# A change to a kernel

A Trainium2 kernel in raw Bass. Each change is traced through the code before it is run; then its result is given, and at the end why.

## The inputs

From the reference program:

~~~python
D_MODEL = 1024
BATCH = 1
SEQ = 512
DEPTH = 1
CTX_LEN = 256
GRID_W = 64
ROPE_BASE = 10000.0
NORM_EPS = 1e-6
DA_HEADS = 4
DA_QK_DIM = 64
DA_V_DIM = 2 * DA_QK_DIM
DA_WIDTH = DA_HEADS * DA_V_DIM
Q_BLOCK = 128
GLA_HEADS = 4
GLA_K_DIM = 64
GLA_V_DIM = 128
GLA_WIDTH = GLA_HEADS * GLA_V_DIM
GLA_GATE_RANK = 16
GLA_GATE_TAU = 16.0
GLA_CHUNK = 64
MIX_WIDTH = DA_WIDTH + GLA_WIDTH
IN_PROJ_SIZES = (DA_HEADS * 2 * DA_QK_DIM, DA_HEADS * 2 * DA_QK_DIM, DA_WIDTH,
                 GLA_HEADS * GLA_K_DIM, GLA_HEADS * GLA_K_DIM, GLA_WIDTH, GLA_WIDTH,
                 GLA_GATE_RANK, GLA_GATE_RANK)
IN_PROJ_DIM = sum(IN_PROJ_SIZES)
N_GROUPS = 4
EXPERTS_PER_GROUP = 8
N_EXPERTS = N_GROUPS * EXPERTS_PER_GROUP
TOP_K = 2
EXPERT_HIDDEN = 512
DISPATCH_BLOCK = 128
DEPTH_2 = 2
D_FF = 2816
FFN_RES_SCALE = 0.5
A_HEADS = 8
A_HEAD_DIM = 64
A_PATTERNS = ((128, 1), (512, 4), (2048, 16))
A_BLOCK = 128
B_HEADS = 4
B_HEAD_DIM = 128
B_CONV = 4
B_CHUNK = 64
C_GROUPS = 4
def setup_inputs(seed=0):
    out = dict(first_inputs(seed))
    for name, value in second_inputs(seed + 1).items():
        if name != "x":
            out[name + "_2"] = value
    return out
def setup_inputs(seed=0):
    import zlib
    import numpy as np
    out = dict(_drawn_inputs(seed))
    spreads = {}
    factors = {'norm_mix_g': 3.892,
     'da_lambda': 6.947,
     'da_subln_g': 36.155,
     'gla_gate_b': 3.247,
     'gla_norm_g': 8.0,
     'router_group_b': 44.168,
     'router_expert_b': 29.824,
     'odd_conv_b_2': 3.826,
     'odd_d_skip_2': 9.578,
     'norm_ffn_g': 8.0}
    for name, (base, spread) in spreads.items():
        noise = np.random.default_rng([zlib.crc32(name.encode()), seed]).standard_normal(out[name].shape)
        drawn = base * np.exp(spread * noise) if base else spread * noise
        out[name] = jnp.asarray(drawn.astype(out[name].dtype))
    for name, factor in factors.items():
        out[name] = (out[name] * factor).astype(out[name].dtype)
    return out
~~~

## The kernel

This version passes the check below. Parts that the changes do not touch are left out, as marked.

~~~python
from contextlib import ExitStack
import numpy as np
import concourse.bass as bass
from concourse import mybir
from concourse.alu_op_type import AluOpType as ALU
F32 = mybir.dt.float32
F32R = mybir.dt.float32r
I32 = mybir.dt.int32
U32 = mybir.dt.uint32
ACT = mybir.ActivationFunctionType
AX = mybir.AxisListType
P = 128
BANK = 512
EPS = 1e-6
D = 1024
KD = D // P
SEQ = 512
CTX = 256
NT = SEQ // P
NC = CTX // P
ALL = NT + NC
CHUNK = 64
NEG = -1e30
RES = 0.5
class Stage(ExitStack):
# ... lines 26 to 28 left out
    def sb(self, name, shape, dt=F32, side=None):
        return self.enter_context(self.nc.sbuf_tensor(f"{self.name}_{name}", shape, dt, side=side))
    def sem(self, name):
        sem = self.enter_context(self.nc.semaphore(f"{self.name}_{name}"))
        self.sems.append(sem.num)
        return sem
    def block(self):
        return self.enter_context(self.nc.Block())
    def __exit__(self, *error):
        done = super().__exit__(*error)
# ... lines 39 to 49 left out
    def link(ins):
        count[0] += 1
        ins.then_inc(sem, 1)
        eng.wait_ge(sem, count[0])
    return link
def constants():
    p = np.arange(P)[:, None]
    f = np.arange(P)[None, :]
    same = (p // CHUNK) == (f // CHUNK)
    parts = {
# ... lines 60 to 74 left out
    parts["half_incl"] = np.where(j <= i, 0.0, NEG)
    parts["half_strict"] = np.where(j < i, 0.0, NEG)
    parts["iota"] = np.broadcast_to(np.arange(64.0)[None, :], (P, 64))
# ... lines 78 to 83 left out
        blocks.append(np.where(times > 0, np.log(np.maximum(times, 1)), NEG))
    parts["windows"] = np.concatenate(blocks, axis=1)
    tok = np.arange(SEQ)
    pos = np.stack([tok // 64, tok % 64], axis=-1).astype(np.float32)
    inv = np.power(np.float32(10000.0), -np.arange(16, dtype=np.float32) / np.float32(16))
# ... lines 89 to 94 stand in the diff
        at[name] = (cols, a.shape[1])
        cols += a.shape[1]
        data.append(a)
    return np.concatenate(data, axis=1), at
CONST_DATA, CONST_AT = constants()
RESIDENT = min(CONST_AT[name][0] for name in ("windows", "rope"))
class Core:
    def __init__(self, nc, args, es):
# ... lines 103 to 105 left out
        self.gains = es.enter_context(nc.sbuf_tensor("norm_gain_cols", [P, 2 * 6 * KD], F32))
        self.rs = es.enter_context(nc.sbuf_tensor("x_inverse_rms", [P, NT], F32))
        self.ps = es.enter_context(nc.psum_tensor("psum_banks", [P, 8, BANK], F32))
# ... lines 109 to 112 left out
    def c(self, name):
        at, n = CONST_AT[name]
        assert at + n <= RESIDENT
        return self.table[:, at:at + n]
    def late_constant(self, stack, name):
        at, n = CONST_AT[name]
        to = stack.enter_context(self.nc.sbuf_tensor(f"const_{name}", [P, n], F32))
        return to[:], (to[:], self.a["const_table"][:, at:at + n])
    def norm_gain(self, layer, n):
        at = (layer * 6 + n) * KD
# ... lines 123 to 128 left out
        block = s.block()
        @block.sync
        def _(sp):
            for dst, src in loads:
                sp.dma_start(dst, src, allow_slow_non_contiguous=True).then_inc(loaded, 16)
            sp.wait_ge(loaded, 16 * len(loads))
MOD_COLS = 2 * D
MOD_BLOCKS = MOD_COLS // BANK
MOD_GROUPS = 6 * D // MOD_COLS
MOD_RING = 8
STRIP = 32
def entry(k, mod_rows, h):
    nc, a = k.nc, k.a
    with Stage(nc, "entry") as s:
        cond, act = s.sb("cond", [P, 2, KD]), s.sb("act", [P, 2, KD])
        bias = s.sb("bias", [P, MOD_GROUPS, BANK])
        first, rest = s.sb("first", [P, BANK]), s.sb("rest", [P, MOD_GROUPS - 1, BANK])
        cols = s.sb("cols", [P, MOD_BLOCKS, P])
# ... lines 147 to 156 left out
        turned, high_ok, whole_ok, low_ok = (s.sem(n) for n in ("turned", "high_ok", "whole_ok", "low_ok"))
        block = s.block()
        wv = a["w_ada"][0].rearrange("(p k) n -> p k n", k=KD)
        rows = [ctx[:, t, :] for t in range(NC)] + [k.x[:, t, :] for t in range(NT)]
# ... lines 161 to 167 left out
        def scale(r, i):
# ... lines 169 to 186 left out
        def _(pe):
# ... lines 188 to 201 left out
                last = nc.tensor.transpose(k.ps[:, 3, c * P:(c + 1) * P], first[:, c * P:(c + 1) * P], k.c("ident"))
            last.then_inc(cols_mm, 1)
            pe.wait_ge(xn_v, ALL // 2)
            pe.wait_ge(xn_s, ALL // 2)
# ... lines 206 to 209 left out
                    last = nc.tensor.transpose(k.ps[:, 4 + n % TURN_BANKS, t * P:(t + 1) * P], xn[:, at + t, i * P:(i + 1) * P], k.c("ident"))
# ... lines 211 to 213 left out
        def _(eng):
# ... lines 215 to 235 left out
            for n, (r, i, at, tiles) in enumerate(jobs):
                eng.wait_ge(turned, n + 1)
                to = h.high[:, i, at * P:(at + tiles) * P]
                nc.scalar.activation(to, k.ps[:, 4 + n % TURN_BANKS, 0:tiles * P], ACT.Identity, bias=shift(r, i),
                                     scale=scale(r, i)).then_inc(high_ok, 1)
# ... lines 241 to 282 left out
        block = s.block()
# ... lines 284 to 320 left out
def turn(k, name, jobs, tiles, ahead=()):
    nc = k.nc
    cols = tiles * P
    split = isinstance(jobs[0][1], Split)
    with Stage(nc, name) as s:
        turned, out_v, out_s = s.sem("turned"), s.sem("out_v"), s.sem("out_s")
# ... lines 327 to 329 left out
        block = s.block()
        @block.sync
        def _(sp):
            load_ahead(sp, ahead, ahead_in)
# ... lines 334 to 343 left out
                    last = nc.tensor.transpose(k.ps[:, i % 8, t * P:(t + 1) * P], src, k.c("ident"))
# ... lines 345 to 378 left out
CHUNK_COLS = 256
class Conv:
    def __init__(self, taps, bias, at, tiles, view=lambda x: x):
        self.taps, self.bias, self.at, self.tiles, self.view = taps, bias, at, tiles, view
# ... lines 383 to 386 left out
def first_chunk(raw, w_dram, first=0):
    return [(raw[:], w_dram.rearrange("(k p) n -> p k n", p=P)[:, :, first:first + CHUNK_COLS])]
def project(k, name, x, w_dram, parts, raw=None, k_tiles=KD, also=(), apart=0):
# ... lines 390 to 393 left out
    with Stage(nc, name) as s:
# ... lines 395 to 407 left out
        block = s.block()
# ... lines 409 to 468 left out
        def run(eng, odd, split, convolve):
            free = free_s if odd else free_v
            split(0, 0, None)
            for part in walk:
                U = len(part.units)
# ... lines 474 to 501 left out
        def _(eng):
# ... lines 503 to 507 left out
            def convolve(part, c, u):
# ... lines 509 to 515 left out
                nc.scalar.activation(part.dest(c, part.units[u]), part.conv.view(acc[:, u, :]), ACT.Silu,
                                     bias=part.conv.shift(tile)).then_inc(silu_ok, 1)
# ... lines 518 to 537 left out
def by_tokens(dst, at=0):
    return lambda c, unit: dst[:, unit[1], bass.ds(c * CHUNK_COLS + at, CHUNK_COLS)]
def token_units(tiles):
    return [("tokens", t) for t in range(tiles)]
def by_features(dst):
    per = CHUNK_COLS // P
# ... lines 544 to 546 left out
DA_H, DA_QK, DA_V = 4, 64, 128
GLA_H, GLA_K, GLA_V, RANK = 4, 64, 128, 16
GLA_QK = GLA_H * GLA_K
TAU = 16.0
KEYS = SEQ + CTX
N_CH = KEYS // CHUNK
CTX_CH = CTX // CHUNK
# ... lines 554 to 563 left out
        for half, (u, w) in enumerate(((x1, x2), (x2, x1))):
# ... lines 565 to 567 left out
        for half, op in enumerate((ALU.subtract, ALU.add)):
            ops.tensor_tensor(xv[:, :, :, half, :], scratch(a, half), scratch(b, half), op).then_inc(turned, 1)
def gates(k, h, w_in, w2, gate_b, g, rotated, table):
    nc = k.nc
    first = 3 * 512 + 2 * GLA_QK + 2 * 512
    with Stage(nc, "gates") as s:
# ... lines 574 to 581 left out
        tiles = list(enumerate(rotated))
        turns = [(s.sb(f"rope_a{n}", [P, 2, 512]), s.sb(f"rope_b{n}", [P, 2, 512]),
                  s.sem(f"rope_products{n}"), s.sem(f"rope_ok{n}")) for n in range(2)]
        block = s.block()
        @block.gpsimd
        def _(pool):
            rope(k, pool, nc.gpsimd, table, tiles[0:2], *turns[0])
        @block.sync
        def _(sp):
            sp.wait_ge(cleared, 2)
            sp.dma_start(raw[:, :, 0:2 * RANK],
                         w_in.rearrange("(k p) n -> p k n", p=P)[:, :, first:first + 2 * RANK]).then_inc(w_in_sem, 16)
            for d in range(2):
                cols = slice(d * GLA_QK, (d + 1) * GLA_QK)
                sp.dma_start(w2b[d * RANK:(d + 1) * RANK, cols], w2[d]).then_inc(w_in_sem, 16)
                sp.dma_start(w2b[2 * RANK:2 * RANK + 1, cols], gate_b[d:d + 1, :]).then_inc(w_in_sem, 16)
# ... lines 598 to 626 left out
        def _(eng):
            eng.wait_ge(w_in_sem, 80)
            nc.scalar.activation(w.high[:], raw[:], ACT.Copy).then_inc(w_high, 1)
            for t in range(ALL):
                eng.wait_ge(zmm, t + 1)
                nc.scalar.activation(g[:, t, :], k.ps[:, 2 + t, :], ACT.Copy).then_inc(zc, 1)
            eng.wait_ge(nab, ALL)
            nc.scalar.activation(na[:], na[:], ACT.Exp).then_inc(exped, 1)
            eng.wait_ge(exped, 1)
            nc.scalar.activation(na[:], na[:], ACT.Ln, bias=1.0).then_inc(lg, 1)
def gla_prepare(k, d, pair, g, qk_t, q_dec, k_inv, k_end_t, decay):
    nc = k.nc
    tri = k.c("tri_bwd" if d else "tri_fwd")
    end = 0 if d else CHUNK - 1
    with Stage(nc, f"gla_prep{d}{pair}") as s:
# ... lines 642 to 645 left out
        block = s.block()
# ... lines 647 to 649 left out
        def _(pe):
            for t in range(ALL):
                at = 0 if t < NC else 1
                col = (t - (NC if at else 0)) * P
# ... lines 654 to 658 left out
        def _(eng):
            eng.wait_ge(mm, 1)
            nc.scalar.activation(b[:, 0:CTX], k.ps[:, 0, 0:CTX], ACT.Copy, scale=1.0 / TAU).then_inc(bc, 1)
            nc.scalar.activation(b[:, CTX:KEYS], k.ps[:, 1, 0:SEQ], ACT.Copy, scale=1.0 / TAU).then_inc(bc, 1)
            eng.wait_ge(bc, 2)
            nc.scalar.activation(e_q[:], b[:, CTX:KEYS], ACT.Exp).then_inc(ee, 1)
            nc.scalar.activation(e_k[:], b[:, CTX:KEYS], ACT.Exp, scale=-1.0).then_inc(ee, 1)
            nc.scalar.activation(decay.unsqueeze(2), ends, ACT.Exp).then_inc(ee, 1)
            eng.wait_ge(dd, 1)
            nc.scalar.activation(diff[:], diff[:], ACT.Exp).then_inc(ee, 1)
        @block.vector
        def _(v):
# ... lines 671 to 676 left out
            nc.vector.tensor_tensor(k_inv, qk_t[:, 2 + pair, CTX:KEYS], e_k[:], ALU.mult).then_inc(out, 1)
            v.wait_ge(ee, 4)
            nc.vector.tensor_tensor(k_end_t, qk_t[:, 2 + pair, :], diff[:], ALU.mult).then_inc(out, 1)
def gla_states(k, d, k_end, vals, decay, states):
    nc = k.nc
    order = scan_order(d)
    with Stage(nc, f"gla_state{d}") as s:
        mm, chain = s.sem("mm"), s.sem("chain")
        cleared = s.sem("cleared")
        block = s.block()
        @block.tensor
        def _(pe):
            for n, c in enumerate(order[:-1]):
                t, half = divmod(c, 2)
# ... lines 691 to 701 left out
        def _(v):
            for pair in range(2):
                nc.vector.memset(states[pair][:, 0, :], 0.0).then_inc(chain, 1)
            for n, c in enumerate(order[:-1]):
                v.wait_ge(mm, n + 1)
                v.wait_ge(chain, 2 * n + 2)
                for pair in range(2):
                    nc.vector.scalar_tensor_tensor(out=states[pair][:, n + 1, :], in0=states[pair][:, n, :],
                                                   scalar=decay[pair][:, c:c + 1], in1=k.ps[:, n % 8, pair * P:(pair + 1) * P],
                                                   op0=ALU.mult, op1=ALU.add).then_inc(chain, 1)
def scan_order(d):
# ... lines 713 to 769 stand in the diff
                eng.wait_ge(used, 2 * t + 2)
                first = 4 + 2 * (t % 2)
                nc.scalar.activation(out(t).rearrange("p (h b n) -> p b h n", b=2, h=2),
                                     k.ps[:, first:first + 2, 0:2 * P].rearrange("p b (h n) -> p b h n", h=2),
# ... lines 774 to 780 stand in the diff
    with Stage(nc, "diff_attn") as s:
        p = s.sb("p", [P, 2, 2, KEYS])
# ... lines 783 to 789 stand in the diff
        small, lam_ok, lam_exp = s.sem("small"), s.sem("lam_sums"), s.sem("lam_exp")
        score, biased, soft = s.sem("score"), s.sem("bias"), s.sem("soft")
        comb, turned, a_in, pv, outc = s.sem("combined"), s.sem("turned"), s.sem("a_t_in"), s.sem("pv"), s.sem("out")
        block = s.block()
        @block.gpsimd
        def _(pool):
            nc.gpsimd.memset(zeros[:], 0.0).then_inc(zeros_ok, 1)
        @block.sync
        def _(sp):
            groups = zeroed.rearrange("(g t p) d -> g p t d", p=P, t=3)
            sp.wait_ge(zeros_ok, 1)
# ... lines 801 to 861 stand in the diff
            for i in range(2):
                link(nc.vector.tensor_tensor(prod[:, i, :], lam_rows[:, 2 * i, :], lam_rows[:, 2 * i + 1, :], ALU.mult))
            for i in range(2):
                nc.vector.tensor_reduce(lam[:, i:i + 1], prod[:, i, :], AX.X, ALU.add).then_inc(lam_ok, 1)
            v.wait_ge(lam_exp, 1)
            link(nc.vector.tensor_tensor(lam[:, 0:1], lam[:, 3:4], lam[:, 2:3], ALU.subtract))
            link(nc.vector.tensor_scalar(lam[:, 0:1], lam[:, 0:1], lambda_init, None, ALU.subtract))
            def maxima(u):
# ... lines 870 to 893 stand in the diff
def norm_heads(k, name, x, groups, width, mult=None, eps=EPS):
    nc = k.nc
    with Stage(nc, name) as s:
        sq = s.sb("sq", [P, groups, width])
        ss, rs = s.sb("ss", [P, groups]), s.sb("rs", [P, groups])
        squared, chain, root = s.sem("squared"), s.sem("chain"), s.sem("root")
        block = s.block()
        @block.scalar
        def _(eng):
            nc.scalar.activation(sq[:], x, ACT.Square).then_inc(squared, 1)
            eng.wait_ge(chain, 2)
            nc.scalar.activation(rs[:], ss[:], ACT.Sqrt).then_inc(root, 1)
# ... lines 906 to 919 left out
        done = s.sem("done")
        block = s.block()
        @block.scalar
        def _(eng):
            for x in parts:
                nc.scalar.activation(x, x, ACT.Silu).then_inc(done, 1)
# ... lines 926 to 929 left out
        block = s.block()
        @block.vector
        def _(v):
            link = in_order(v, chain)
            factor = gain.unsqueeze(1).to_broadcast([P, NT, D])
            link(nc.vector.tensor_tensor(y, y, factor, ALU.mult))
            link(nc.vector.tensor_tensor(k.x[:], k.x[:], y, ALU.add))
def first_mixer(k, es, mod_rows):
    nc, a = k.nc, k.a
    w_in = a["w_in"][0]
    q_dec = [[None] * 2 for _ in range(2)]
    outer = es.enter_context(ExitStack())
    def sb(stack, name, shape):
        return stack.enter_context(nc.sbuf_tensor(name, shape, F32))
    with ExitStack() as st:
        h_t = split_sb(st, nc, "h_t", [P, KD, KEYS], side="right")
        entry(k, mod_rows, h_t)
        tok = sb(outer, "tok", [P, ALL, 5 * 512])
# ... lines 948 to 959 stand in the diff
    gla_v = tok[:, :, 3 * 512:4 * 512]
    with ExitStack() as st:
        q_t, k_t = sb(st, "q_t", [P, DA_H, SEQ]), sb(st, "k_t", [P, DA_H, KEYS])
# ... lines 963 to 969 stand in the diff
                       k.expert_rows)
    with ExitStack() as st:
        q_dec, k_inv, k_end, states, decay = ([], [], [], [], [])
        for d in range(2):
            q_dec.append([sb(st, f"q_dec{d}{i}", [P, SEQ]) for i in range(2)])
            k_inv.append([sb(st, f"k_inv{d}{i}", [P, SEQ]) for i in range(2)])
            states.append([sb(st, f"states{d}{i}", [P, N_CH, GLA_V]) for i in range(2)])
        for d in range(2):
            with ExitStack() as st2:
                k_end = [sb(st2, f"k_end{d}{i}", [P, ALL, P]) for i in range(2)]
                decay = [sb(st2, f"decay{d}{i}", [P, N_CH]) for i in range(2)]
                k_end_t = [sb(st2, f"k_end_t{d}{i}", [P, KEYS]) for i in range(2)]
                for i in range(2):
                    gla_prepare(k, d, i, g, qk_t, q_dec[d][i][:], k_inv[d][i][:], k_end_t[i][:], decay[i][:])
# ... lines 984 to 990 stand in the diff
               [(y[:, :, 512:1024], gate_r)])
    with ExitStack() as st:
        y_t = split_sb(st, nc, "mix_t", [P, KD, SEQ])
        raw = sb(st, "w_out_chunk", [P, KD, CHUNK_COLS])
        proj = tok[:, 0:NT, 0:D]
# ... lines 996 to 1010 left out
        done = s.sem("done")
        block = s.block()
        @block.vector
        def _(v):
            for scale, gain in pairs:
                nc.vector.scalar_tensor_tensor(out=scale, in0=scale, scalar=1.0, in1=gain, op0=ALU.add,
                                               op1=ALU.mult).then_inc(done, 1)
# ... lines 1018 to 1020 left out
        done = s.sem("done")
        block = s.block()
        @block.vector
        def _(v):
            nc.vector.tensor_scalar(x, x, factor, None, ALU.mult).then_inc(done, 1)
GROUPS, PER_GROUP = 4, 8
N_E = GROUPS * PER_GROUP
TOP = 2
HID = 512
ROWS = 64
# ... lines 1031 to 1033 left out
PIECES = 3
HT = HID // P
def narrow_projection(k, name, h, w_rows, bias, n, out):
    nc = k.nc
    with Stage(nc, name) as s:
# ... lines 1039 to 1041 left out
        mm, lt_ok, turned = s.sem("mm"), s.sem("biased"), s.sem("turned")
        block = s.block()
# ... lines 1044 to 1051 left out
                last = nc.tensor.transpose(k.ps[:, 1, t * n:(t + 1) * n], lt[:, t * P:(t + 1) * P], k.c("ident")[0:n, 0:n])
            last.then_inc(turned, 1)
        @block.scalar
        def _(eng):
            nc.scalar.activation(w.high[:], w_rows[:], ACT.Copy).then_inc(w_high, 1)
        @block.vector
        def _(v):
# ... lines 1059 to 1061 left out
            nc.vector.tensor_scalar(lt[:], k.ps[0:n, 0, :], bias, None, ALU.add).then_inc(lt_ok, 1)
            v.wait_ge(turned, 1)
            nc.vector.tensor_copy(out, k.ps[:, 1, 0:NT * n].rearrange("p (t n) -> p t n", t=NT))
def route(k, logits, weights, dest, block_e):
    nc = k.nc
    with Stage(nc, "route") as s:
# ... lines 1068 to 1076 left out
        both, pos = small("both", NT, N_E), small("pos", NT, N_E)
# ... lines 1078 to 1082 left out
        first = s.sb("first", [P, N_E])
# ... lines 1084 to 1089 left out
        block = s.block()
        @block.scalar
        def _(eng):
            eng.wait_ge(ready, 1)
            nc.scalar.activation(ge[:], ge[:], ACT.Exp).then_inc(exps, 1)
            eng.wait_ge(ready, 2)
            nc.scalar.activation(top[1][:], top[1][:], ACT.Exp).then_inc(exps, 1)
        @block.tensor
        def _(pe):
            pe.wait_ge(both_ok, 1)
            rhs = both[:].rearrange("p t e -> p (t e)")
            nc.tensor.matmul(k.ps[:, 0, 0:NT * N_E], k.c("before"), rhs, start=True, stop=True)
            nc.tensor.matmul(k.ps[:, 1, 0:NT * N_E], k.c("ones"), rhs, start=True, stop=True).then_inc(mm, 1)
# ... lines 1103 to 1175 left out
        block = s.block()
# ... lines 1177 to 1188 left out
        block = s.block()
        @block.gpsimd
        def _(pool):
            for n in range(NT * TOP):
                pool.indirect_dma_start(out=rows[:, n, :], out_offset=None, in_=table,
                                        in_offset=bass.IndirectOffsetOnAxis(ap=dest[:, n:n + 1], axis=0)).then_inc(loaded, 16)
            pool.wait_ge(loaded, 16 * NT * TOP)
# ... lines 1196 to 1198 left out
    w, rows = weights[n % PIECES], (KD, KD, HT)[n % PIECES]
# ... lines 1200 to 1203 left out
        block = s.block()
        @block.sync
        def _(sp):
            for n in range(2):
                piece_load(sp, ring, n, (0, 1), weights, k.experts_in)
def experts(k, name, start, units, block_e, table, ring, weights):
    nc = k.nc
    R = 4
# ... lines 1212 to 1217 left out
    with Stage(nc, name) as s:
# ... lines 1219 to 1226 left out
        block = s.block()
# ... lines 1228 to 1230 left out
        def _(sp):
# ... lines 1232 to 1238 left out
            with if_used(sp):
                load_x(0)
                load_x(1)
                for u in range(units):
                    pair = pair_of(u)
                    for part in range(PIECES):
# ... lines 1245 to 1247 left out
                        if n >= R:
                            used = (n - R) // PIECES + 1
# ... lines 1250 to 1272 left out
                    last = nc.tensor.transpose(k.ps[:, q // 4, (q % 4) * P:(q % 4 + 1) * P], x[:, u % 2, q::KD], k.c("ident"))
# ... lines 1274 to 1299 left out
                        last = nc.tensor.transpose(k.ps[:, 4, c * P:(c + 1) * P], hh[:, c::HT], k.c("ident"))
# ... lines 1301 to 1355 left out
        row0, both, scaled, added = s.sem("row0"), s.sem("both"), s.sem("gated"), s.sem("added")
        squares, mean, root, inverse, x_ok = (s.sem(n) for n in ("squares", "mean", "root", "inverse", "x_ok"))
        block = s.block()
# ... lines 1359 to 1409 left out
        block = s.block()
        @block.vector
        def _(v):
            link = in_order(v, chain)
            link(nc.vector.tensor_tensor(x, x, gain.unsqueeze(1).to_broadcast([P, NT, D]), ALU.mult))
            if shift is not None:
                link(nc.vector.tensor_tensor(x, x, shift.unsqueeze(1).to_broadcast([P, NT, D]), ALU.add))
def everywhere(row):
    return row.to_broadcast([P, row.shape[1]])
def first_experts(k, es, mod_rows):
    nc, a = k.nc, k.a
    table = k.expert_rows
    def sb(stack, name, shape, dt=F32):
        return stack.enter_context(nc.sbuf_tensor(name, shape, dt))
    outer = es.enter_context(ExitStack())
# ... lines 1425 to 1432 left out
        rows = sb(st, "mod_rows2", [P, 3, D])
# ... lines 1434 to 1457 left out
        rows = sb(st, "expert_rows_sb", [P, NT * TOP, D])
# ... lines 1459 to 1471 left out
        buf = s.sb("rows", [P, P])
        loaded, turned, done = s.sem("loaded"), s.sem("turned"), s.sem("done")
        block = s.block()
        @block.sync
        def _(sp):
            at = 0
            for src, dst in rows:
                sp.dma_start(buf[at:at + dst.shape[1], :], src).then_inc(loaded, 16)
                at += dst.shape[1]
        @block.tensor
        def _(pe):
            pe.wait_ge(loaded, 16 * len(rows))
            nc.tensor.transpose(k.ps[:, 0, 0:total], buf[0:total, :], k.c("ident")[0:total, 0:total]).then_inc(turned, 1)
        @block.vector
        def _(v):
            v.wait_ge(turned, 1)
            at = 0
            for _, dst in rows:
                nc.vector.tensor_copy(dst, k.ps[:, 0, at:at + dst.shape[1]]).then_inc(done, 1)
                at += dst.shape[1]
class Seam:
    def __init__(self, k, s, rows, ready, factor, gain, next_gain, u, junk, part, xn, stats):
        self.k, self.rows, self.ready, self.factor = k, rows, ready, factor
# ... lines 1495 to 1501 left out
        self.turned, self.high_ok, self.low_ok = s.sem("turned"), s.sem("high_ok"), s.sem("low_ok")
    def moment(self, x, t):
        at = (NT if x else 0) + t
        return self.stats[:, at:at + 1]
    def banks(self, t):
        return self.k.ps[:, 2 * t:2 * t + 2, :].rearrange("p b (i n) -> p (b i) n", n=P)
# ... lines 1508 to 1516 left out
                last = nc.tensor.transpose(self.banks(t)[:, i, :], self.xn[:, t % 2, i * P:(i + 1) * P], self.k.c("ident"))
# ... lines 1518 to 1652 left out
        block = s.block()
# ... lines 1654 to 1779 left out
        def _(pool):
            seam.pool(pool)
def features_to_tokens(k, name, sources, dst):
    n = len(sources)
    per = min(4, n)
# ... lines 1785 to 1790 left out
        scaled_v, scaled_s, turned = s.sem("scaled_v"), s.sem("scaled_s"), s.sem("turned")
        high_ok, low_ok = s.sem("high_ok"), s.sem("low_ok")
        ahead_in = s.sem("ahead_in")
        block = s.block()
        @block.sync
        def _(sp):
            load_ahead(sp, ahead, ahead_in)
# ... lines 1798 to 1802 left out
                    last = nc.tensor.transpose(k.ps[:, i, t * P:(t + 1) * P], xn[:, t, i * P:(i + 1) * P], k.c("ident"))
# ... lines 1804 to 1806 left out
        def _(eng):
            for t in range(1, NT, 2):
                nc.scalar.activation(xn[:, t, :], k.x[:, t, :], ACT.Copy, scale=k.rs[:, t:t + 1]).then_inc(scaled_s, 1)
            for i in range(KD):
                eng.wait_ge(turned, i + 1)
                nc.scalar.activation(u.high[:, i, :], k.ps[:, i, :], ACT.Copy, scale=gain[:, i:i + 1]).then_inc(high_ok, 1)
# ... lines 1813 to 1825 left out
        block = s.block()
        @block.sync
        def _(sp):
            load_ahead(sp, ahead, ahead_in)
        @block.tensor
        def _(pe):
            seam.tensor(pe)
        @block.scalar
        def _(eng):
            seam.scalar(eng)
        @block.vector
        def _(v):
            seam.vector(v)
        @block.gpsimd
        def _(pool):
            seam.pool(pool)
# ... lines 1842 to 1851 left out
def ffn(k, name, layer, which, raw, u, next_gain=None, ahead=((), ()), out=None):
    gain = k.a["norm_w_2"][layer][4 * which + 1:4 * which + 2]
    with ExitStack() as st:
        st.enter_context(k.nc.sbuf_tensor(f"{name}_before_hidden", [P, 40], F32))
# ... lines 1856 to 1861 left out
        negated, exped, logged, done = s.sem("negated"), s.sem("exped"), s.sem("logged"), s.sem("done")
        block = s.block()
        @block.vector
        def _(v):
            nc.vector.scalar_tensor_tensor(out=na[:], in0=x, scalar=-1.0, in1=x, op0=ALU.mult, op1=ALU.min).then_inc(negated, 1)
            v.wait_ge(logged, 1)
            nc.vector.scalar_tensor_tensor(out=out, in0=x, scalar=0.0, in1=na[:], op0=ALU.max, op1=ALU.add).then_inc(done, 1)
        @block.scalar
        def _(eng):
            eng.wait_ge(negated, 1)
            nc.scalar.activation(na[:], na[:], ACT.Exp).then_inc(exped, 1)
            eng.wait_ge(exped, 1)
            nc.scalar.activation(na[:], na[:], ACT.Ln, bias=1.0).then_inc(logged, 1)
# ... lines 1875 to 1878 left out
    scale = WIN_D ** -0.5
    pairs = WIN_H // 2
    units = [(pair, t) for pair in range(pairs) for t in range(NT - 1, -1, -1)]
    U = len(units)
    with Stage(nc, "windows") as s:
        sc, p, pt = s.sb("scores", [P, 3, 2, SEQ]), s.sb("p", [P, 2, 2, SEQ]), s.sb("p_t", [P, 2, 2, SEQ])
        heads = s.sb("heads", [P, NT, 2 * pairs * WIN_D])
        mx, den = s.sb("mx", [P, U, 2]), s.sb("den", [P, U, 2])
        score, masked, biased, soft = s.sem("score"), s.sem("masked"), s.sem("bias"), s.sem("soft")
        inverse, turned, pt_in = s.sem("inverse"), s.sem("turned"), s.sem("pt_in")
        pv, out_ok = s.sem("pv"), s.sem("out_ok")
        final, high_ok, low_ok = s.sem("final"), s.sem("high_ok"), s.sem("low_ok")
        block = s.block()
# ... lines 1892 to 1913 left out
                        last = nc.tensor.transpose(k.ps[:, 4 + hh, q * P:(q + 1) * P], p[:, u % 2, hh, q * P:(q + 1) * P], k.c("ident"))
# ... lines 1915 to 1938 left out
                    last = nc.tensor.transpose(k.ps[:, pair, t * P:(t + 1) * P], heads[:, t, pair * P:(pair + 1) * P], k.c("ident"))
# ... lines 1940 to 2015 left out
        lg, lnr, last = s.sb("log_gates", [P, 2, BLOCKS]), s.sb("lnr", [P, 2, BLOCKS]), s.sb("last", [P, BLOCKS])
        beta_log, g, cum, ebias, tmp = (s.sb(x, [P, BLOCKS]) for x in ("beta_log", "g", "cum", "ebias", "tmp"))
        w_high, w_low, mm, lt_ok, turned, squared, summed = (s.sem(x) for x in (
            "w_high", "w_low", "mm", "lt_ok", "turned", "squared", "summed"))
        picked, negated, exped, logged, chain, ss_ok, lnr_ok = (s.sem(x) for x in (
            "picked", "negated", "exped", "logged", "chain", "ss_ok", "lnr_ok"))
        alog_ok, g_ok, sums_mm, steps, outs, masked = (s.sem(x) for x in ("alog_ok", "g_ok", "sums_mm", "steps", "outs", "masked"))
        block = s.block()
# ... lines 2024 to 2128 left out
        def _(v):
            link = in_order(v, chain)
            v.wait_ge(mm, 1)
            link(nc.vector.tensor_copy(cum, k.ps[:, 0, 0:n]))
            link(nc.vector.tensor_copy(last, k.ps[:, 1, 0:n]))
            nc.vector.tensor_tensor(rest, last, cum, ALU.subtract).then_inc(sub, 1)
        @block.scalar
        def _(eng):
            eng.wait_ge(chain, 1)
            nc.scalar.activation(exps, cum, ACT.Exp).then_inc(done, 1)
            nc.scalar.activation(ends, k.ps[:, 2:4, 0:n], ACT.Exp).then_inc(done, 1)
            eng.wait_ge(sub, 1)
            nc.scalar.activation(rest, rest, ACT.Exp).then_inc(done, 1)
# ... lines 2142 to 2149 left out
        def own(hp):
            return slice(hp * CHUNK, (hp + 1) * CHUNK)
# ... lines 2152 to 2215 left out
        def _(pe):
            for n, (side, g) in enumerate(jobs):
                for b in range(4):
                    c, hh = divmod(g * 4 + b, 2)
                    last = nc.tensor.transpose(k.ps[:, n, b * P:(b + 1) * P], pair_columns(qkv, 2 + 2 * side + hh, c), k.c("ident"))
                last.then_inc(turned, 1)
# ... lines 2222 to 2251 left out
        def own(hp):
            return slice(hp * CHUNK, (hp + 1) * CHUNK)
# ... lines 2254 to 2322 left out
        def own(hp):
            return slice(hp * CHUNK, (hp + 1) * CHUNK)
# ... lines 2325 to 2340 left out
        def _(v):
            for g in range(4):
                v.wait_ge(u_mm, g + 1)
                nc.vector.tensor_copy(u[:, g * 4:(g + 1) * 4, :].rearrange("p b n -> p (b n)"), k.ps[:, g, :]).then_inc(u_ok, 1)
        @block.scalar
        def _(eng):
            for g in range(2):
                eng.wait_ge(w_mm, g + 1)
                for hp in range(2):
                    nc.scalar.activation(w_t[:, hp, g * 8:(g + 1) * 8, :].rearrange("p b n -> p (b n)"), k.ps[:, 4 + 2 * g + hp, :], ACT.Copy).then_inc(w_ok, 1)
# ... lines 2351 to 2359 left out
        def own(hp):
            return slice(hp * CHUNK, (hp + 1) * CHUNK)
# ... lines 2362 to 2406 left out
        def _(eng):
            nc.scalar.activation(z_t[:], z_t[:], ACT.Silu).then_inc(silu_ok, 1)
            for c in range(chunks):
                eng.wait_ge(o_mm, c + 1)
                nc.scalar.activation(out[:, 2 * c:2 * c + 2, :], pairs(2 + c % 2), ACT.Copy).then_inc(o_ok, 1)
# ... lines 2412 to 2422 left out
        def _(sp):
            load_ahead(sp, ahead, ahead_in)
        @block.tensor
        def _(pe):
            for n, (hh, part) in enumerate(jobs):
                for c in range(4):
                    last = nc.tensor.transpose(k.ps[:, n, c * P:(c + 1) * P], o[:, 2 * (part * 4 + c) + hh, :], k.c("ident"))
                last.then_inc(turned, 1)
# ... lines 2431 to 2446 left out
        def _(eng):
            for n in range(4):
                eng.wait_ge(gated, 2 * n + 2)
                nc.scalar.activation(part_of(mix.high, n), part_of(whole, n), ACT.Copy).then_inc(high_ok, 1)
# ... lines 2451 to 2455 left out
        def _(v):
            link = in_order(v, chain)
            for step in steps:
                link(step(k.nc.vector))
# ... lines 2460 to 2464 left out
        def _(eng):
            k.nc.scalar.activation(x, x, func).then_inc(done, 1)
# ... lines 2467 to 2472 left out
        def sb(stack, name, shape):
            return stack.enter_context(nc.sbuf_tensor(f"even_{name}", shape, F32))
# ... lines 2475 to 2681 left out
        def sb(stack, name, shape):
            return stack.enter_context(nc.sbuf_tensor(f"odd_{name}", shape, F32))
# ... lines 2684 to 2783 left out
~~~

## The check

Each version is built for the chip and then run in the instruction-level simulator with its race detector on. The run must end, and the outputs must be finite and agree with the reference within bounds. A version can fail by a data race, a semaphore race, a deadlock, NaN or inf, wrong values, a read of memory that it has not written, or a refusal by the build. The simulator fills memory that was never written with NaN and refuses most reads of bytes that still belong to an earlier tile. The race detector takes semaphore waits and drains, with what follows from them, as order. Queue order serves between TensorE's matmuls and transposes, except in the row-tile case below; on another engine it does not order a compute instruction's write after an earlier compute instruction's read, whatever the distance. It also counts as data races, when nothing orders them, two engines on one PSUM bank and 32-partition quadrant, reads included; two matmuls from different row tiles of one tiling mode into one bank and quadrant; and two Pool instructions in which different Q7 cores both read or both write the same 16 partitions, the cores being counted from each operand's start partition. A wait on an engine's compute instruction covers its earlier compute instructions. Most reads of SBUF or PSUM bytes last written under another tensor's name are refused, padding included.

## Change 1, to the kernel above

~~~diff
--- before.py
+++ after.py
@@ -89,6 +89,8 @@
     ang = (pos[:, :, None] * inv).astype(np.float32).reshape(SEQ, 32)
     rope = np.concatenate([np.cos(ang), np.sin(ang)], axis=1)
     parts["rope"] = rope.reshape(NT, P, 64).transpose(1, 0, 2).reshape(P, NT * 64)
+    parts["half_fwd"] = j <= i
+    parts["half_bwd"] = j >= i
     at, cols, data = {}, 0, []
     for name, a in parts.items():
         a = np.ascontiguousarray(a, dtype=np.float32)
@@ -713,57 +715,67 @@
     if d == 0:
         return list(range(N_CH))
     return list(range(CTX_CH))[::-1] + list(range(CTX_CH, N_CH))[::-1]
-def gla_output(k, q_dec, k_inv, vals, states, out):
+def gla_output(k, q_dec, k_inv, vals, states, out, masks):
     nc = k.nc
     orders = [scan_order(d) for d in range(2)]
     with Stage(nc, "gla_out") as s:
-        sc = s.sb("scores", [P, 2, GLA_H * P])
-        score, masked, used, done, copied = s.sem("score"), s.sem("masked"), s.sem("used"), s.sem("done"), s.sem("copied")
+        sc = s.sb("scores", [P, 2, 2, 2, CHUNK])
+        score, masked, used, copied = s.sem("score"), s.sem("masked"), s.sem("used"), s.sem("copied")
         block = s.block()
         units = [(t, d) for t in range(NT) for d in range(2)]
-        def region(first, h):
-            return k.ps[:, first + h % 2, (h // 2) * P:(h // 2 + 1) * P]
+        def own(half):
+            return slice(half * CHUNK, (half + 1) * CHUNK)
+        def score_bank(n, h):
+            return k.ps[:, 2 * (n % 2) + h % 2, (h // 2) * CHUNK:(h // 2 + 1) * CHUNK]
+        def out_bank(t, h):
+            return k.ps[:, 4 + 2 * (t % 2) + h % 2, (h // 2) * P:(h // 2 + 1) * P]
         @block.tensor
         def _(pe):
             def scores(n):
                 t, d = units[n]
                 if n >= 2:
                     pe.wait_ge(masked, n - 1)
-                for h in range(GLA_H):
-                    rows = slice((h % 2) * GLA_K, (h % 2 + 1) * GLA_K)
-                    last = nc.tensor.matmul(region(2 * (n % 2), h), k_inv[d][h // 2][rows, t * P:(t + 1) * P],
-                                            q_dec[d][h // 2][rows, t * P:(t + 1) * P], start=True, stop=True)
+                for pair in range(2):
+                    for half in range(2):
+                        cols = slice((2 * t + half) * CHUNK, (2 * t + half + 1) * CHUNK)
+                        for hp in range(2):
+                            last = nc.tensor.matmul(score_bank(n, 2 * pair + hp)[own(half), :], k_inv[d][pair][own(hp), cols],
+                                                    q_dec[d][pair][own(hp), cols], start=True, stop=True)
                 last.then_inc(score, 1)
+            def outputs(n):
+                t, d = units[n]
+                if t >= 2 and d == 0:
+                    pe.wait_ge(copied, t - 1)
+                for pair in range(2):
+                    for half in range(2):
+                        c = 2 * t + half
+                        for hp in range(2):
+                            nc.tensor.matmul(out_bank(t, 2 * pair + hp)[own(half), :], q_dec[d][pair][own(hp), c * CHUNK:(c + 1) * CHUNK],
+                                             states[d][pair][own(hp), orders[d].index(CTX_CH + c), :],
+                                             start=d == 0 and pair == 0, stop=False, skip_group_check=True)
+                pe.wait_ge(masked, n + 1)
+                for pair in range(2):
+                    for hp in range(2):
+                        h = 2 * pair + hp
+                        for half in range(2):
+                            last = nc.tensor.matmul(out_bank(t, h)[own(half), :], sc[own(half), n % 2, hp, pair, :],
+                                                    vals[own(half), NC + t, h * P:(h + 1) * P],
+                                                    start=False, stop=d == 1, skip_group_check=True)
+                last.then_inc(used, 1)
             scores(0)
-            for n, (t, d) in enumerate(units):
+            for n in range(len(units)):
                 if n + 1 < len(units):
                     scores(n + 1)
-                pe.wait_ge(masked, n + 1)
-                if t >= 2 and d == 0:
-                    pe.wait_ge(copied, t - 1)
-                for h in range(GLA_H):
-                    rows = slice((h % 2) * GLA_K, (h % 2 + 1) * GLA_K)
-                    o = region(4 + 2 * (t % 2), h)
-                    at = (h % 2) * 2 * P + (h // 2) * P
-                    nc.tensor.matmul(o, sc[:, n % 2, at:at + P], vals[:, NC + t, h * P:(h + 1) * P],
-                                     start=d == 0 and h < 2, stop=False, skip_group_check=True)
-                    for half in range(2):
-                        c = 2 * t + half
-                        last = nc.tensor.matmul(o[half * CHUNK:(half + 1) * CHUNK, :],
-                                                q_dec[d][h // 2][rows, c * CHUNK:(c + 1) * CHUNK],
-                                                states[d][h // 2][rows, orders[d].index(CTX_CH + c), :],
-                                                start=False, stop=d == 1, skip_group_check=True)
-                last.then_inc(used, 1)
+                outputs(n)
         @block.vector
         def _(v):
             for n, (t, d) in enumerate(units):
                 v.wait_ge(score, n + 1)
                 if n >= 2:
                     v.wait_ge(used, n - 1)
-                tri = k.c("tri_bwd" if d else "tri_fwd")
-                nc.vector.tensor_tensor(sc[:, n % 2, :].rearrange("p (b h n) -> p b h n", b=2, h=2),
-                                        k.ps[:, 2 * (n % 2):2 * (n % 2) + 2, 0:2 * P].rearrange("p b (h n) -> p b h n", h=2),
-                                        tri.unsqueeze(1).unsqueeze(1).to_broadcast([P, 2, 2, P]), ALU.mult).then_inc(masked, 1)
+                first = 2 * (n % 2)
+                nc.vector.tensor_tensor(sc[:, n % 2], k.ps[:, first:first + 2, 0:2 * CHUNK].rearrange("p b (h n) -> p b h n", h=2),
+                                        masks[d].unsqueeze(1).unsqueeze(1).to_broadcast([P, 2, 2, CHUNK]), ALU.mult).then_inc(masked, 1)
         @block.scalar
         def _(eng):
             for t in range(NT):
@@ -774,7 +786,6 @@
                                      ACT.Copy).then_inc(copied, 1)
 def diff_attention(k, q_t, k_t, vals, lam_rows, lambda_init, out, zeroed):
     nc = k.nc
-    scale = DA_QK ** -0.5
     KT = KEYS // P
     units = [(h, t) for h in range(DA_H) for t in range(NT)]
     U = len(units)
@@ -783,7 +794,7 @@
         a = s.sb("a", [P, 2, KEYS])
         at_ = s.sb("a_t", [P, 2, KEYS])
         mx = s.sb("mx", [P, 2 * U])
-        den = s.sb("den", [P, 2 * U])
+        den, inv, ratio = s.sb("den", [P, 2 * U]), s.sb("inv", [P, 2 * U]), s.sb("ratio", [P, U])
         lam = s.sb("lam", [P, 4])
         prod = s.sb("prod", [P, 2, DA_QK])
         zeros, zeros_ok, zeros_out = s.sb("zeros", [P, 3, D]), s.sem("zeros_ok"), s.sem("zeros_out")
@@ -801,61 +812,69 @@
             for n in range(groups.shape[0]):
                 sp.dma_start(groups[n], zeros[:]).then_inc(zeros_out, 16)
             sp.wait_ge(zeros_out, 16 * groups.shape[0])
+        def banks(n):
+            first = 2 * (n % 3)
+            return k.ps[:, first:first + 2, :].rearrange("p b n -> p (b n)")[:, 0:KEYS]
+        def turned_banks():
+            return k.ps[:, 6:8, :].rearrange("p b n -> p (b n)")[:, 0:KEYS]
+        def out_bank(u):
+            at = KEYS - BANK + (u % 2) * P
+            return k.ps[:, 7, at:at + P]
         @block.tensor
         def _(pe):
             def scores(u):
                 h, t = units[u]
-                for m in range(2):
-                    n = 2 * u + m
-                    if n >= 2:
-                        pe.wait_ge(soft, n - 1)
-                    rows = slice(m * DA_QK, (m + 1) * DA_QK)
-                    for b, (at, w) in enumerate(((0, 512), (512, KEYS - 512))):
-                        last = nc.tensor.matmul(k.ps[:, 2 * m + b, 0:w], q_t[rows, h, t * P:(t + 1) * P],
+                if 2 * u + 2 > 3:
+                    pe.wait_ge(soft, 2 * u - 1)
+                for at, w in ((0, BANK), (BANK, KEYS - BANK)):
+                    for m in range(2):
+                        rows = slice(m * DA_QK, (m + 1) * DA_QK)
+                        last = nc.tensor.matmul(banks(2 * u + m)[:, at:at + w], q_t[rows, h, t * P:(t + 1) * P],
                                                 k_t[rows, h, at:at + w], start=True, stop=True)
-                    last.then_inc(score, 1)
+                        if at:
+                            last.then_inc(score, 1)
+            def values(u):
+                h = units[u][0]
+                pe.wait_ge(a_in, u + 1)
+                if u >= 1:
+                    pe.wait_ge(outc, u)
+                for q in range(KT):
+                    last = nc.tensor.matmul(out_bank(u), at_[:, u % 2, q * P:(q + 1) * P], vals[:, q, h * P:(h + 1) * P],
+                                            start=q == 0, stop=q == KT - 1)
+                last.then_inc(pv, 1)
             scores(0)
-            for u in range(U + 1):
+            for u in range(U):
                 if u + 1 < U:
                     scores(u + 1)
                 if u:
-                    w = u - 1
-                    h = units[w][0]
-                    pe.wait_ge(a_in, w + 1)
-                    if w >= 2:
-                        pe.wait_ge(outc, w - 1)
-                    for q in range(KT):
-                        last = nc.tensor.matmul(k.ps[:, 6 + w % 2, 0:P], at_[:, w % 2, q * P:(q + 1) * P],
-                                                vals[:, q, h * P:(h + 1) * P], start=q == 0, stop=q == KT - 1)
-                    last.then_inc(pv, 1)
-                if u < U:
-                    pe.wait_ge(comb, u + 1)
-                    for q in range(KT):
-                        b, col = divmod(q, 4)
-                        last = nc.tensor.transpose(k.ps[:, 4 + b, col * P:(col + 1) * P], a[:, u % 2, q * P:(q + 1) * P], k.c("ident"))
-                    last.then_inc(turned, 1)
-        def banks(m):
-            return k.ps[:, 2 * m:2 * m + 2, :].rearrange("p b n -> p (b n)")[:, 0:KEYS]
+                    values(u - 1)
+                pe.wait_ge(comb, u + 1)
+                for q in range(KT):
+                    if q == BANK // P and u:
+                        pe.wait_ge(outc, u)
+                    last = nc.tensor.transpose(turned_banks()[:, q * P:(q + 1) * P], a[:, u % 2, q * P:(q + 1) * P], k.c("ident"))
+                last.then_inc(turned, 1)
+            values(U - 1)
         @block.scalar
         def _(eng):
             eng.wait_ge(lam_ok, 2)
             nc.scalar.activation(lam[:, 2:4], lam[:, 0:2], ACT.Exp).then_inc(lam_exp, 1)
-            for u in range(U + 1):
-                if u < U:
-                    for m in range(2):
-                        n = 2 * u + m
-                        eng.wait_ge(biased, n + 1)
-                        if u >= 2:
-                            eng.wait_ge(comb, u - 1)
-                        nc.scalar.activation(p[:, u % 2, m, :], banks(m), ACT.Exp, bias=mx[:, n:n + 1], scale=scale,
-                                             accum_out=den[:, n:n + 1]).then_inc(soft, 1)
+            def copy(u):
+                eng.wait_ge(turned, u + 1)
+                if u >= 2:
+                    eng.wait_ge(pv, u - 1)
+                nc.scalar.activation(at_[:, u % 2, :], turned_banks(), ACT.Copy).then_inc(a_in, 1)
+            for u in range(U):
+                for m in range(2):
+                    n = 2 * u + m
+                    eng.wait_ge(biased, n + 1)
+                    if u >= 2:
+                        eng.wait_ge(comb, u - 1)
+                    nc.scalar.activation(p[:, u % 2, m, :], banks(n), ACT.Exp, bias=mx[:, n:n + 1],
+                                         accum_out=den[:, n:n + 1]).then_inc(soft, 1)
                 if u:
-                    w = u - 1
-                    eng.wait_ge(turned, w + 1)
-                    if w >= 2:
-                        eng.wait_ge(pv, w - 1)
-                    nc.scalar.activation(at_[:, w % 2, :], k.ps[:, 4:6, :].rearrange("p b n -> p (b n)")[:, 0:KEYS],
-                                         ACT.Copy).then_inc(a_in, 1)
+                    copy(u - 1)
+            copy(U - 1)
         @block.vector
         def _(v):
             link = in_order(v, small)
@@ -870,24 +889,23 @@
                 for m in range(2):
                     n = 2 * u + m
                     v.wait_ge(score, n + 1)
-                    link(nc.vector.tensor_reduce(mx[:, n:n + 1], banks(m), AX.X, ALU.max))
-                    nc.vector.tensor_scalar(mx[:, n:n + 1], mx[:, n:n + 1], -scale, None, ALU.mult).then_inc(biased, 1)
+                    nc.vector.tensor_reduce(mx[:, n:n + 1], banks(n), AX.X, ALU.max, negate=True).then_inc(biased, 1)
             def copy_out(u):
                 h, t = units[u]
                 v.wait_ge(pv, u + 1)
-                nc.vector.tensor_copy(out(t)[:, h * P:(h + 1) * P], k.ps[:, 6 + u % 2, 0:P]).then_inc(outc, 1)
+                nc.vector.tensor_scalar(out(t)[:, h * P:(h + 1) * P], out_bank(u), inv[:, 2 * u:2 * u + 1], None, ALU.mult).then_inc(outc, 1)
             maxima(0)
             for u in range(U):
                 if u + 1 < U:
                     maxima(u + 1)
                 v.wait_ge(soft, 2 * u + 2)
-                link(nc.vector.reciprocal(den[:, 2 * u:2 * u + 2], den[:, 2 * u:2 * u + 2]))
-                link(nc.vector.tensor_tensor(den[:, 2 * u + 1:2 * u + 2], den[:, 2 * u + 1:2 * u + 2], lam[:, 0:1], ALU.mult))
+                link(nc.vector.reciprocal(inv[:, 2 * u:2 * u + 2], den[:, 2 * u:2 * u + 2]))
+                link(nc.vector.scalar_tensor_tensor(out=ratio[:, u:u + 1], in0=den[:, 2 * u:2 * u + 1], scalar=inv[:, 2 * u + 1:2 * u + 2],
+                                                    in1=lam[:, 0:1], op0=ALU.mult, op1=ALU.mult))
                 if u >= 2:
                     v.wait_ge(turned, u - 1)
-                link(nc.vector.tensor_scalar(a[:, u % 2, :], p[:, u % 2, 0, :], den[:, 2 * u:2 * u + 1], None, ALU.mult))
-                nc.vector.scalar_tensor_tensor(out=a[:, u % 2, :], in0=p[:, u % 2, 1, :], scalar=den[:, 2 * u + 1:2 * u + 2],
-                                               in1=a[:, u % 2, :], op0=ALU.mult, op1=ALU.add).then_inc(comb, 1)
+                nc.vector.scalar_tensor_tensor(out=a[:, u % 2, :], in0=p[:, u % 2, 1, :], scalar=ratio[:, u:u + 1],
+                                               in1=p[:, u % 2, 0, :], op0=ALU.mult, op1=ALU.add).then_inc(comb, 1)
                 if u:
                     copy_out(u - 1)
             copy_out(U - 1)
@@ -948,12 +966,13 @@
         qk_t = sb(outer, "gla_qk_t", [P, 4, KEYS])
         g = sb(outer, "log_gates", [P, ALL, 2 * GLA_QK])
         rope_table, rope_load = k.late_constant(outer, "rope")
+        half_masks, mask_loads = zip(*(k.late_constant(outer, x) for x in ("half_fwd", "half_bwd")))
         project(k, "mix_in", h_t, w_in, [
             (0, 512, token_units(ALL)[NC:], by_tokens(tok)),
             (512, 2 * 512, token_units(ALL), by_tokens(tok, 512)),
             (3 * 512 + 2 * GLA_QK, 512, token_units(ALL), by_tokens(tok, 3 * 512)),
             (3 * 512, 2 * GLA_QK, feature_units([(0, 512), (512, 256)]), by_features(qk_t)),
-            (3 * 512 + 2 * GLA_QK + 512, 512, token_units(ALL)[NC:], by_tokens(tok, 4 * 512))], also=[rope_load], apart=96)
+            (3 * 512 + 2 * GLA_QK + 512, 512, token_units(ALL)[NC:], by_tokens(tok, 4 * 512))], also=[rope_load, *mask_loads], apart=96)
         gates(k, h_t, w_in, a["gla_gate_w2"][0], a["gla_gate_b"][0], g, [tok[:, NC + t, 0:1024] for t in range(NT)], rope_table)
     y = sb(outer, "mix", [P, NT, D])
     da_v = tok[:, :, 2 * 512:3 * 512]
@@ -963,7 +982,8 @@
         lam_rows = sb(st, "lam_rows", [P, 4, DA_QK])
         load_all(k, "lam_in", [(lam_rows[:], a["da_lambda"].to_broadcast([P, 4, DA_QK]))])
         turn(k, "turn_qk", [([tok[:, NC + t, i * P:(i + 1) * P] for t in range(NT)],
-                             q_t[:, i, :] if i < 4 else k_t[:, i - 4, CTX:KEYS], None, None) for i in range(8)], NT)
+                             q_t[:, i, :] if i < 4 else k_t[:, i - 4, CTX:KEYS], DA_QK ** -0.5 if i < 4 else None, None)
+                            for i in range(8)], NT)
         turn(k, "turn_kc", [([tok[:, t, (4 + i) * P:(5 + i) * P] for t in range(NC)],
                              k_t[:, i, 0:CTX], None, None) for i in range(4)], NC)
         diff_attention(k, q_t, k_t, da_v, lam_rows, 0.8 - 0.6, lambda t: y[:, t, 0:512],
@@ -984,7 +1004,7 @@
                 turn(k, f"turn_kend{d}", [([k_end_t[i][:, t * P:(t + 1) * P]], k_end[i][:, t, :], None, None)
                                           for i in range(2) for t in range(ALL)], 1)
                 gla_states(k, d, k_end, gla_v, decay, states[d])
-        gla_output(k, q_dec, k_inv, gla_v, states, lambda t: y[:, t, 512:1024])
+        gla_output(k, q_dec, k_inv, gla_v, states, lambda t: y[:, t, 512:1024], half_masks)
     gate_r = tok[:, NC:ALL, 4 * 512:5 * 512]
     silu_rows(k, "silu_r", [gate_r])
     norm_heads(k, "norm_mix_heads", y[:].rearrange("p t (h n) -> p (t h) n", n=P), NT * 8, P,
~~~

### Trace

1. The hunks.
- `constants`: adds `half_fwd`, `half_bwd` after `rope`.
- `gla_output`: `sc` shrinks to `[P,2,2,2,CHUNK]`; scores become 64×64 blocks in banks 0-3; `outputs(n)` writes banks 4-7, state matmuls first; `masks[d]` replaces `tri`; semaphores `masked`, `copied`, `used`.
- `diff_attention`: `scale` removed; new `inv`, `ratio`; `banks(n)` rings over banks 0-5; `turned_banks()` takes banks 6-7; `out_bank(u)` lies in bank 7; new waits on `soft` and `outc`.
- Vector block: `negate=True` reduce; `copy_out` scales by `inv`; the combine uses `ratio`.
- `first_mixer`: two late constants, two more `also` loads, scale passed to `turn_qk`, `half_masks` passed on.

2. Constants. Both parts are appended after `rope`, so `RESIDENT` is unchanged. `j`, `i` are those of `half_incl`; their definitions are left out, so the mask orientation cannot be tested. The handling of `also` and of the third job field of `turn` is left out as well.

3. Execution order: `project`, `gates`, `turn_qk`, `turn_kc`, `diff_attention`, then the GLA stages and `gla_output`. `diff_attention` is traced first.

4. Score ring. `banks(n)` starts at `2*(n%3)`: n=0 banks 0-1, n=1 banks 2-3, n=2 banks 4-5, n=3 banks 0-1. KEYS=768 gives 512 columns in the first bank and 256 in the second. Can `scores(u)` overwrite banks still being read? It writes n=2u and 2u+1, last used by 2u-3 and 2u-2. For u=1 the test 4>3 holds and `pe.wait_ge(soft, 1)` covers the exp of n=0, the earlier user of banks 0-1. For u=2, soft≥3 covers n=1 and n=2. For u=15, soft≥29 covers n=27 and 28. Each exp follows `biased`, so the reduce is covered too; that wait closes the ring.

5. Row tiles in `scores`. m=0 uses rows 0-63 and m=1 rows 64-127; 2u and 2u+1 differ mod 3, so within one call the banks are disjoint. Across calls the `soft` wait of step 4 orders reuse. `score` rises only under `if at:`, once per m, attached to the later matmul of that m: values 2u+1 and 2u+2, matching `v.wait_ge(score, n + 1)`. The Trainium skill page "PSUM — Partial Sum Buffer" states that matmuls complete in program order, so the `at=0` matmul is covered.

6. Bank 7 has three kinds of users. `turned_banks()` column 512-767 is bank 7 columns 0-255, written by transposes q=4,5 and read by `copy`. `out_bank(u)` has `at = 256 + (u%2)*128`, columns 256-383 or 384-511. The columns are disjoint, but the same page counts two engines on one bank and quadrant as a collision whatever the columns. All accesses span 128 partitions. PE order: T(0), values(0), T(1), values(1), and so on.
- values(w) against copy(w): `pe.wait_ge(a_in, u + 1)` orders it.
- values(w) against copy_out(w-1): `pe.wait_ge(outc, u)` orders it.
- T(u) q≥4 against copy_out(u-1): at `q == BANK // P` = 4, `pe.wait_ge(outc, u)`.
- T(u) against copy(u-1): values(u-1) precedes T(u) on the PE queue and waited `a_in ≥ u`.
- copy(u) against copy_out(u-1), two readers: copy(u) waits `turned ≥ u+1`, raised after the `outc ≥ u` wait.
- copy_out(u) against copy(u): `pv ≥ u+1` follows `a_in ≥ u+1`.
- copy(u+1) against values(u): `turned ≥ u+2` is a later PE instruction.
Every pair is ordered. `start=q == 0` clears bank 7's bits only, with no other group open.

7. Deadlock? T(1) q=4 needs outc≥1. Vector order: maxima(0), maxima(1), comb(0), maxima(2), comb(1), copy_out(0). maxima(2) needs score≥6; PE issues scores(2) before values(0) and T(1), after soft≥3. ACT order: exp0, exp1, exp2, exp3, copy(0), exp4. exp2 and exp3 need only maxima(1). copy(0) needs T(0), which needs comb(0). values(0) then gives pv=1 and copy_out(0) runs. At u=2: scores(3) needs soft≥5, exp4 after copy(0), with comb≥1 and maxima(2); all available. values(1) needs copy(1), after exp5 and T(1), and outc≥1. The last trip: T(15) waits outc≥15, given after comb(15); copy(15), values(15), copy_out(15) follow. No cycle forms.

8. Vector values and SBUF. `a = p1*ratio + p0`, with `ratio = den0*inv1*lam`; multiplied by `inv0` in `copy_out` this is `p0/den0 + lam*p1/den1`, the old expression. Output partitions are query tokens, matching `inv`. `inv` and `ratio` are written under `link` before their reads. The two pointer scalars are fp32 and all start at partition 0. The write of `a[:, u%2]` keeps `turned ≥ u-1`; `p` keeps `comb ≥ u-1`; `at_` keeps `pv ≥ u-1`. `mx` is written once per column and read after `biased`. On `negate=True` the Trainium skill does not say.

9. `gla_output` scores. `score_bank(n,h)` picks bank `2*(n%2)+hp`; the row tile is `own(hp)`. Each bank therefore sees one row tile: bank 0 rows 0-63, bank 1 rows 64-127. Columns 0-63 for pair 0, 64-127 for pair 1, both partition halves: the vector read `0:2*CHUNK` is fully written. Every matmul is `start=True, stop=True`, so cleared bits are harmless. `masked ≥ n-1` protects reuse. The view `p b h n` gives `sc[p, slot, hp, pair]`, the index used later.

10. Accumulation bits in `outputs`. For t=0, d=0: pair 0, half 0 starts bank 4 quadrants 0-1; half 1 starts quadrants 2-3; pair 1 finds columns 128-255 clear and overwrites. Later matmuls add. `copied ≥ t-1` comes before the first write. The arithmetic holds.

11. Row tiles in `outputs`: do two row tiles meet in one bank and quadrant? State matmuls take `q_dec[...][own(hp), ...]`, K=64, M=64, row tile hp, into bank `4 + 2*(t%2) + hp`, partitions `own(half)`. Intra matmuls take `sc[own(half), ...]`, K=64, M=64, the same tiling mode, row tile half, into the same bank and partitions. For n=0: bank 4 partitions 64-127 is written by the state matmul (hp=0, half=1) from rows 0-63, then by the intra matmul (h=0, half=1) from rows 64-127. Bank 5 partitions 0-63 gets rows 64-127, then rows 0-63. Different row tiles, same bank, same quadrants.

12. What stands between them? Only `pe.wait_ge(masked, n + 1)`. `masked=1` comes from the vector multiply, which waited `score ≥ 1`, the end of scores(0). PE order is scores(0), scores(1), state matmuls of unit 0, so the state matmuls come after the instruction that `score` covers and carry no increment. The wait says nothing about their completion, and queue order does not serve across row tiles. The old first matmul used `sc[:, ...]` with K=128, another tiling mode, and each bank's K=64 matmuls shared one row tile. The same gap recurs from the intra matmuls of n=0 to the state matmuls of n=1, with no wait on `used`. This is an unordered pair on every schedule.

13. Remaining places. `sc` reuse keeps `used ≥ n-1`; the scalar copy waits `used ≥ 2t+2` and reads columns 0-255, all written. SBUF growth is small: masks and `inv`, `ratio`, against a smaller `sc`.

14. Weighing. `diff_attention` runs first and its riskiest accesses, in bank 7, close on the `outc` and `a_in` waits. Left-out lines (mask orientation, `turn` scale, `also` count) and `negate` give no printed fault. The row-tile conflict of steps 11-12 is structural and met at the first unit of `gla_output`, before any output comparison. The forecast is a data race on PSUM banks 4 and 5.

Verdict before the run: it fails with a data race (chance of passing: 7 in 100).

### Result

The version failed with a data race.

~~~text
PsumBankConflict: PSUM bank conflict (core 0): PE WRITE(psum_banks) and the earlier PE WRITE(psum_banks) both use PSUM bank 4, partitions 64-95, and nothing orders them: the earlier instruction is PE instruction #2097 and engine PE is only synchronized with PE instructions through #2082. PSUM collision: two Tensor Engine matmuls from different row tiles (stationary operands at SBUF partitions 0 and 64, tiling mode 64x64) write the same PSUM bank quadrant (partitions 64-127 and 64-127) without ordering. The PE array runs different row tiles of one tiling mode concurrently; on trn2 this is NRT error 1004 (PSUM_COLLISION) at 4 or more fp32 columns per matmul and silently wrong sums at 1-2 columns.
Prior Instruction I-3766 :  PE Matmult out=[dt.float32@psum_banks_set+264320:[[4096, 64], [1, 128]]] in=[dt.float32@states01_set+640:[[1536, 64], [1, 128]], dt.float32@q_dec01_set+64:[[512, 64], [1, 64]]] start_tensor_calc=False stop_tensor_calc=False tile_size=(64, 64) tile_position=(0, 64) 
Current Instruction I-3770 :  PE Matmult out=[dt.float32@psum_banks_set+264192:[[4096, 64], [1, 128]]] in=[dt.float32@tok_set+989696:[[15360, 64], [1, 128]], dt.float32@gla_out_scores_set+32768:[[512, 64], [1, 64]]] start_tensor_calc=False stop_tensor_calc=False tile_size=(64, 64) tile_position=(64, 64) 
~~~

## Trying a fix

Steps 11 and 12 found it: I-3766 is unit 0's state matmul (pair 1, half 1, hp 0), I-3770 its intra matmul (h 0, half 1), in bank 4; #2082 ends `scores(0)`. A repair that keeps this issue order, these row tiles and these banks must order state before intra matmuls, and intra before the next direction's state matmuls.

~~~diff
--- before.py
+++ after.py
@@ -722,4 +722,5 @@
         sc = s.sb("scores", [P, 2, 2, 2, CHUNK])
         score, masked, used, copied = s.sem("score"), s.sem("masked"), s.sem("used"), s.sem("copied")
+        carried = s.sem("carried")
         block = s.block()
         units = [(t, d) for t in range(NT) for d in range(2)]
@@ -747,11 +748,15 @@
                 if t >= 2 and d == 0:
                     pe.wait_ge(copied, t - 1)
+                if d == 1:
+                    pe.wait_ge(used, n)
                 for pair in range(2):
                     for half in range(2):
                         c = 2 * t + half
                         for hp in range(2):
-                            nc.tensor.matmul(out_bank(t, 2 * pair + hp)[own(half), :], q_dec[d][pair][own(hp), c * CHUNK:(c + 1) * CHUNK],
+                            last = nc.tensor.matmul(out_bank(t, 2 * pair + hp)[own(half), :], q_dec[d][pair][own(hp), c * CHUNK:(c + 1) * CHUNK],
                                              states[d][pair][own(hp), orders[d].index(CTX_CH + c), :],
                                              start=d == 0 and pair == 0, stop=False, skip_group_check=True)
+                last.then_inc(carried, 1)
+                pe.wait_ge(carried, n + 1)
                 pe.wait_ge(masked, n + 1)
                 for pair in range(2):
~~~

`carried` counts one finished state group per unit, so the intra matmuls follow it; `used >= n` at d == 1 orders the second direction after the first. At d == 0 the banks alternate, and `copied` covers their reuse. Both new waits count increments already issued on the PE queue, so no cycle arises. The remaining risk is a wrong value hidden so far: the mask orientation and the scale in `turn` rest on left-out lines. Chance of passing: 86 in 100.

The patched version passed the check.

The pass confirms that the two PE waits order both directions' state and intra matmuls in the simulator; the patched version was not run on a chip. It cures the fault, giving up the overlap of state with intra matmuls within each tile's banks. The 64×64 blocks and the rest of the change stay. Neither `carried` nor the `used` wait was tested alone. The printed code shows no other place to mend.

## Why change 1 failed

The rule comes from the message and from the Trainium skill page "PSUM — Partial Sum Buffer", which agree: matmuls from different row tiles of one tiling mode may not write one bank and quadrant unless something, such as a semaphore wait, orders them.

The original kernel was protected by a 128-row `sc` matmul and one 64-row tile per bank.

A chip would be harmed where the two overlap: that page reports an error from 4 columns, and these write 128 (not run).

The trace in hindsight. Steps 11 and 12 decided it, and they hold: they named the bank, the partitions and the two row tiles, and showed that `masked` covers only `scores(0)`.

In step 8, "The two pointer scalars" are the two tensors `inv` and `ratio`, which are read as three operands, `inv[:, 2 * u + 1:2 * u + 2]`, `ratio[:, u:u + 1]` and `inv[:, 2 * u:2 * u + 1]`; the finding does not depend on it.

Step 2 left the mask orientation, `also` and the `turn` scale open as left-out lines, and step 8 left `negate=True` open. The patched version keeps all four, which settles them in the simulator only. Step 12's second gap, into the state matmuls of n=1, was not reached by the failing run; the patched version closes it with `pe.wait_ge(used, n)`.

To carry over. When a change shrinks a matmul's tile, moves its operands' start partition, or moves its output to another bank or quadrant, list for each PSUM bank and quadrant the row tile of every writer. Where two row tiles of one tiling mode meet, check that a drain or a wait orders them, and that the wait traces back to an increment on the earlier matmul or on a TensorE matmul or transpose between the two.
